# A change to a kernel

A Trainium2 kernel in raw Bass. Each change is traced through the code before it is run; then its result is given, and at the end why.

## The inputs

From the reference program:

~~~python
D_MODEL = 1024
BATCH = 1
SEQ = 256
DEPTH = 1
N_HEADS = 8
HEAD_DIM = 64
ATTN_WIDTH = N_HEADS * HEAD_DIM
IDX_HEADS = 8
IDX_DIM = 64
TOPK_MAX = 256
Q_BLOCK = 128
CONV_CH = 512
CONV_WIDTH = 31
D_FF = -(-8 * D_MODEL // (3 * 256)) * 256
N_MOD = 6
EPS = 1e-6
CHUNK = 64
N_MEM = 256
ROPE_THETA = 10000.0
NEG = -1e30
A_HEADS = 4
A_DK = 64
A_DV = 2 * A_DK
A_QK_W = A_HEADS * 2 * A_DK
A_WIDTH = A_HEADS * A_DV
B_HEADS = 8
B_DH = 64
B_WIDTH = B_HEADS * B_DH
B_LEFT_CHUNKS = 8
B_MAX_REL = 256
X_HEADS = 4
X_DH = D_MODEL // X_HEADS
D_FF_2 = -(-(8 * D_MODEL) // (3 * 256)) * 256
OFF_QA = 0
OFF_KA = OFF_QA + A_QK_W
OFF_VA = OFF_KA + A_QK_W
OFF_QB = OFF_VA + A_WIDTH
OFF_KB = OFF_QB + B_WIDTH
OFF_VB = OFF_KB + B_WIDTH
OFF_GA = OFF_VB + B_WIDTH
OFF_GB = OFF_GA + D_MODEL
IN_COLS = OFF_GB + D_MODEL
_drawn_inputs = setup_inputs
def setup_inputs(seed=0):
    out = dict(first_inputs(seed))
    for name, value in second_inputs(seed + 1).items():
        if name != "x":
            out[name + "_2"] = value
    return out
def setup_inputs(seed=0):
    import zlib
    import numpy as np
    out = dict(_drawn_inputs(seed))
    spreads = {}
    factors = {'norm_mix_g': 4.509,
     'b_dw': 6.16,
     'conv_ln_g': 8.0,
     'conv_ln_b': 8.0,
     'norm_ffn_g': 7.095,
     'lam_q1_2': 8.0,
     'lam_k1_2': 3.133,
     'rel_bias_2': 7.682,
     'norm_cross_g_2': 8.0,
     'norm_mem_g_2': 7.19,
     'lam_q2_2': 3.784,
     'lam_k2_2': 2.764,
     'norm_ffn_g_2': 8.0}
    for name, (base, spread) in spreads.items():
        noise = np.random.default_rng([zlib.crc32(name.encode()), seed]).standard_normal(out[name].shape)
        drawn = base * np.exp(spread * noise) if base else spread * noise
        out[name] = __import__('jax').numpy.asarray(drawn.astype(out[name].dtype))
    for name, factor in factors.items():
        out[name] = (out[name] * factor).astype(out[name].dtype)
    return out
~~~

## The kernel

This version passes the check below. Parts that the changes do not touch are left out, as marked.

~~~python
from contextlib import ExitStack
import concourse.bass as bass
from concourse import mybir
from concourse.alu_op_type import AluOpType as ALU
F32 = mybir.dt.float32
F32R = mybir.dt.float32r
ACT = mybir.ActivationFunctionType
AX_X = mybir.AxisListType.X
P = 128
SEQ = 256
TT = SEQ // P
D = 1024
KD = D // P
W = 512
DFF = 2816
KF = DFF // P
GW = 256
NSLAB_FF = DFF // GW
EPS = 1e-6
HEADS, DH = 8, 64
TOPK = 64
# ... lines 22 to 27 stand in the diff
PIECE = 1024
RAW = 4
RING = 4
IN1 = 5192
IN2 = 5120
C_Q, C_K, C_V, C_QI, C_KI, C_WI, C_U, C_GA, C_GB = 0, 512, 1024, 1536, 2048, 2112, 2120, 3144, 4168
E_QA, E_KA, E_VA, E_QB, E_KB, E_VB, E_GA, E_GB = 0, 512, 1024, 1536, 2048, 2560, 3072, 4096
SMALL = C_U - C_KI
LATE_SLOT = (2, 4, 0, 1)
IN1_COLS = (C_U, C_U + W, C_QI, C_Q, C_K, C_V, C_GA, C_GA + W, C_GB, C_GB + W)
IN2_COLS = (E_QB, E_KB, E_QA, E_KA, E_VB)
def constants(np):
    parts = {}
    i = np.arange(P)
    parts["ident"] = np.eye(P)
    parts["ones"] = np.ones((P, P))
    parts["half"] = np.full((P, KD), -0.5)
    parts["mean512"] = np.full((P, P), 1.0 / 512)
    rel = i[None, :] - i[:, None]
    parts["rel"] = np.concatenate([rel - P, rel], 1) * 8.0
    parts["causal"] = np.concatenate([np.zeros((P, P)), np.where(rel <= 0, 0.0, NEG)], 1)
    late = (i[None, :] // 64) > (i[:, None] // 64)
    parts["chunk"] = np.concatenate([np.zeros((P, P)), np.where(late, -8e30, 0.0)], 1)
    inv = 1.0 / (10000.0 ** (np.arange(0, 64, 2, dtype=np.float32) / np.float32(64)))
    ang = np.arange(SEQ, dtype=np.float32)[:, None] * inv.astype(np.float32)[None, :]
    cos, sin = np.cos(ang).astype(np.float32), np.sin(ang).astype(np.float32)
    parts["cos"] = np.concatenate([cos, cos], 1).reshape(TT, P, 64).transpose(1, 0, 2).reshape(P, TT * 64)
    parts["sin"] = np.concatenate([-sin, sin], 1).reshape(TT, P, 64).transpose(1, 0, 2).reshape(P, TT * 64)
    at, n = {}, 0
    for name, a in parts.items():
# ... lines 58 to 64 stand in the diff
P_PA, U_PA = 41, 11
P_PC, U_PC = 45, 13
P_OUT1, U_OUT1 = 49, 15
P_FI1, U_FI1 = 57, 17
P_FO1, U_FO1 = 101, 17
P_K0, U_K0 = 123, 19
P_IN2, U_IN2 = 127, 20
P_UB, U_UB = 175, 32
P_UA, U_UA = 179, 34
P_OUT2, U_OUT2 = 183, 36
P_CQ, U_CQ = 193, 38
P_V1, U_V1 = 191, 39
P_CQ1, U_CQ1 = 199, 40
P_CO, U_CO = 203, 41
P_FI2, U_FI2 = 211, 43
P_FO2, U_FO2 = 255, 43
P_END = 277
def block_of(p):
# ... lines 83 to 87 left out
    return 2 * b + (b < 2)
def native(p):
    return NATIVE_FIRST <= p <= NATIVE_LAST
def split_count(p):
    return p - min(max(p - NATIVE_FIRST, 0), NATIVE_LAST + 1 - NATIVE_FIRST)
def slot_freed(p):
    return max(q for q in range(p) if not native(q) and split_count(q) == split_count(p) - RING) + 1
N_H1, N_H2, N_FINAL1, N_M2, N_CR, N_F2, N_FINAL2 = range(7)
F_OF = {N_H1: 0, N_H2: 1, N_M2: 2, N_CR: 3, N_F2: 4}
V_MIX, V_FFN, V_MIX2, V_CROSS, V_MEM, V_FFN2, V_CLG, V_CLB, V_BDW, V_SUB, V_ADA = \
    0, 8, 16, 24, 32, 40, 48, 52, 56, 60, 61
V_ROWS = V_ADA + 48
FILL = (2,) + (1,) * 14 + (0,)
ADA_AT = (0, 1, 2, 7, 8, 9, 10, 11)
MIXED = (("h", E_VA), ("k", W), ("h", E_GA), ("h", E_GA + W), ("h", E_GB), ("h", E_GB + W), ("v", 0))
FILL2 = (1,) * 24
AHEAD2 = (0,) * 2 + (1,) * 22
ROPE = (((0, 0), (0, 1)), ((0, 2), (1, 0)), ((1, 1), (1, 2)))
# ... lines 106 to 112 stand in the diff
def build(nc, a, out):
    import numpy as np
    table, cols = constants(np)
    const_dram = nc.inline_tensor(table, name="shape_constants")
    cursor = [16512]
    def region(nbytes):
        at = cursor[0]
        cursor[0] += (nbytes + 31) // 32 * 32
        return at
    def sb(name, shape, dtype=F32, at=None):
        n = 4
        for s in shape[1:]:
            n *= s
        return nc.alloc_sbuf_tensor_at(name, shape, dtype, offset=region(n) if at is None else at)
    raw = sb("raw_weights", [P, RAW, BLK])
    w_hi = sb("w_hi", [P, RING, PIECE], F32R)
    w_lo = sb("w_lo", [P, RING, PIECE], F32R)
    a_hi = sb("a_hi", [P, KD, SEQ], F32R)
    a_lo = sb("a_lo", [P, KD, SEQ], F32R)
    x = sb("x_residual", [P, TT, D])
    z_at = region(2 * KF * SEQ * 4)
    z = sb("z_projected", [P, TT, IN1], at=z_at)
    xs_z = sb("scaled_rows_early", [P, TT, D], at=z_at)
    ada_start = [sb(f"ada_start{n}", [P, BLK], at=z_at + 8192 * (n + 1)) for n in range(4)]
    f_hi = sb("ff_hi", [P, KF, SEQ], F32R, at=z_at)
    f_lo = sb("ff_lo", [P, KF, SEQ], F32R, at=z_at + KF * SEQ * 4)
    f_at = region(KD * SEQ * 4)
    f_h1 = sb("feature_rows_early", [P, KD, SEQ], at=f_at)
    mem_hi = sb("mem_hi", [P, KD, SEQ], F32R, at=f_at)
    m_at = region(KD * SEQ * 4)
    mem_lo = sb("mem_lo", [P, KD, SEQ], F32R, at=m_at)
    ada_start += [sb("ada_start4", [P, BLK], at=m_at), sb("ada_start5", [P, BLK], at=f_at)]
    g_at = region(2 * D * 4)
    g_mix = sb("gate_mix_rows", [P, D], at=g_at)
# ... lines 147 to 153 stand in the diff
        return const[:, c0 + lo:(c1 if hi is None else c0 + hi)]
    ident, ones, mean512 = C("ident"), C("ones"), C("mean512")
    vt = sb("vectors_T", [P, V_ROWS])
    modT = sb("modulation_T", [P, 48])
    gain1 = sb("gain_h1", [P, KD])
    gain2 = sb("gain_h2", [P, KD])
    taps = sb("conv_taps_T", [P, CG, TAPS])
    stat = sb("row_stats", [P, 64])
    d_stat = sb("component_stats", [P, 32])
    top8 = sb("top8", [P, 8])
    wi_s = sb("index_weights", [P, TT, HEADS])
    lam = sb("lambda_parts", [P, 4, 64])
    kiT = sb("kiT", [P, SEQ])
    u_at = region(24576)
    xs_u = sb("scaled_rows", [P, TT, D], at=u_at)
    f_u = sb("feature_rows", [P, KD, SEQ], at=u_at + 8192)
    ada_raw = sb("ada_raw", [P, 2, BLK], at=u_at)
    vec_rows = sb("vector_rows", [P, P], at=u_at + 16384)
    ada_tail = sb("ada_tail", [P, BLK], at=u_at + 16384)
    tap_rows = sb("tap_rows", [TAPS, W], at=u_at + 16384 + 512)
    qT = sb("qT", [P, CG, SEQ], at=u_at)
    kT = sb("kT", [P, CG, SEQ], at=u_at + 4096)
    qiT = sb("qiT", [P, CG, SEQ], at=u_at + 8192)
    conv_in = sb("conv_in", [P, CG, PAD + SEQ], at=u_at + 14336)
    conv_out = sb("conv_out", [P, CG, SEQ], at=u_at + 14336 + 4576)
    conv_sq = sb("conv_sq", [P, CG, SEQ], at=u_at + 8192)
    qaT = sb("qaT", [P, CG, SEQ], at=u_at)
    kaT = sb("kaT", [P, CG, SEQ], at=u_at + 4096)
    qbT = sb("qbT", [P, CG, SEQ], at=u_at + 8192)
    kbT = sb("kbT", [P, CG, SEQ], at=u_at + 12288)
    rel_rows = sb("rel_bias_rows", [P, HEADS, SEQ], at=u_at + 16384)
    mem_rows = sb("mem_rows", [P, TT, D], at=u_at + 16384)
    k0_rows = sb("key_rows_first", [P, TT, W], at=u_at + 8192)
    qxT = sb("qxT", [P, KD, SEQ], at=u_at)
    qx_rows = sb("qx_rows", [P, TT, D], at=u_at + 8192)
    w_at = region(13 * 1024)
# ... lines 190 to 197 left out
    conv_hi = sb("conv_hi", [P, CG, SEQ], F32R, at=z_at + C_QI * 4)
    conv_lo = sb("conv_lo", [P, CG, SEQ], F32R, at=z_at + (IN1 + C_QI) * 4)
# ... lines 200 to 202 left out
    assert cursor[0] <= 229344, cursor[0]
    y_rows = z[:, :, C_V:C_V + W]
    y2_rows = z[:, :, W:2 * W]
    k_rows = mem_v = z[:, :, E_QB:E_QB + D]
    merged = z[:, :, 0:D]
# ... lines 208 to 212 left out
    hi_ready, lo_ready, piece_used = S("hi_ready"), S("lo_ready"), S("piece_used")
# ... lines 214 to 217 left out
    final_landed = S("final_landed")
# ... lines 219 to 231 left out
    sem = Named()
# ... lines 233 to 282 left out
    def _(sp):
        sp.dma_start(c_cols[:], a["c"].rearrange("o (k p) -> p (o k)", p=P), allow_slow_non_contiguous=True).then_inc(sem["c_landed"], 16)
        early = cols["half"][1]
        sp.dma_start(const[:, 0:early], const_dram[:, 0:early]).then_inc(sem["const_landed"], 16)
        rows = [("norm_mix_g", V_MIX, 8), ("norm_ffn_g", V_FFN, 8), ("norm_mix_g_2", V_MIX2, 8),
                ("norm_cross_g_2", V_CROSS, 8), ("norm_mem_g_2", V_MEM, 8), ("norm_ffn_g_2", V_FFN2, 8),
                ("conv_ln_g", V_CLG, 4), ("conv_ln_b", V_CLB, 4), ("b_dw", V_BDW, 4), ("subln_g_2", V_SUB, 1),
                ("b_ada", V_ADA, 48)]
        for name, r, n in rows:
            sp.dma_start(vec_rows[r:r + n, :], a[name].rearrange("o (k p) -> (o k) p", p=P)).then_inc(small_landed, 16)
        sp.dma_start(tap_rows[:], a["w_dw"].rearrange("o t i c -> (o t i) c")).then_inc(small_landed, 16)
        sp.wait_ge(*ada_signal(1))
        sp.dma_start(x[:], a["x"].rearrange("o (t p) d -> p (o t) d", p=P)).then_inc(sem["x_landed"], 16)
        def load(b, src, wide=None, i=0, step=0):
            if b >= RAW:
                q = last_piece_of(b - RAW)
                if native(q):
                    sp.wait_ge(piece_used, q + 1)
                else:
                    sp.wait_ge(lo_ready, split_count(q) + 1 + i * step)
# ... lines 303 to 305 left out
            elif wide == "pair":
                dst = dst.rearrange("p (k h n) -> p k h n", k=4, h=2)
                sp.dma_start(dst[:, :, 1, :], src[1]).then_inc(second_landed[b % RAW], 16)
                dst, src = dst[:, :, 0, :], src[0]
            elif wide == "long":
                dst = dst.rearrange("p (k n) -> p k n", k=2)
                if pair_blocks(b):
                    sp.dma_start(dst[:, 1, :], src[:, 1, :]).then_inc(second_landed[b % RAW], 16)
                    dst, src = dst[:, 0, :], src[:, 0, :]
            else:
                dst = dst.rearrange("p (k n) -> p k n", k=4)
            sp.dma_start(dst, src).then_inc(raw_landed[b % RAW], 16)
        for j in range(2):
            sp.wait_ge(*ada_signal(6 + j))
            load(j, slab_src(w2["w_in"], 4 * j, IN1_COLS[0]))
        load(2, w2["w_in"].rearrange("(k p) n -> p k n", p=P)[:, :, C_KI:C_U], "small")
        load(3, slab_src(w2["w_in"], 0, IN1_COLS[1]))
        sp.dma_start(const[:, early:], const_dram[:, early:]).then_inc(sem["shapes_landed"], 16)
        load(4, slab_src(w2["w_in"], 4, IN1_COLS[1]))
# ... lines 325 to 331 stand in the diff
        for c in range(2):
            load(b + c, slab_src(w2["w_attn_proj"], 0, c * W))
        for c in range(2):
            load(b + 2 + c, slab_src(w2["w_conv_proj"], 0, c * W))
        b = 25
        for j in range(4):
            load(b + j, slab_src(w2["w_out"], 4 * (j // 2), (j % 2) * W))
        def load_ff(b, win, wout):
            for j in range(2):
                load(b + j, pair_src(win, 4 * j, 0), "pair")
            with sp.Fori(0, 5) as i:
                for j in range(4):
                    load(b + 2 + j, pair_src(win, 4 * (j % 2), i * 2 + (1 + j // 2)), "pair", i, 8)
            b += 22
            v = wout.rearrange("(k p) n -> p k n", p=P)
            for j in range(3):
                load(b + j, v[:, 2 * j:2 * j + 2, :], "long")
            with sp.Fori(0, 2) as i:
# ... lines 350 to 355 stand in the diff
        sp.wait_ge(sem["mem_turned"], 4)
        sp.wait_ge(sem["mem_sumsq"], TT)
        src = bass.AP(tensor=rb.tensor, offset=rb.offset + 1 + P, ap=[[1, P], [2 * SEQ + 1, HEADS], [1, SEQ]])
        sp.dma_start(rel_rows[:], src).then_inc(sem["rel_landed"], 16)
        for j in range(2):
            load(62 + j, slab_src(w2["w_ckv_2"], 4 * j, 0))
        for s, c in enumerate(IN2_COLS):
            for j in range(2):
                load(64 + 2 * s + j, slab_src(w2["w_in_2"], 4 * j, c))
        for m, (kind, c) in enumerate(MIXED):
            for j in range(2):
                load(74 + 2 * m + j, slab_src(w2["w_in_2" if kind == "h" else "w_ckv_2"], 4 * j, c + D * (kind == "v")))
        for n, name in ((88, "w_up_b_2"), (90, "w_up_a_2")):
            for c in range(2):
                load(n + c, slab_src(w2[name], 0, c * W))
        for j in range(4):
            load(92 + j, slab_src(w2["w_out_2"], 4 * (j // 2), (j % 2) * W))
        sp.wait_ge(sem["final1_done"], TT)
        sp.dma_start(final_g[:], a["norm_final_g_2"].partition_broadcast(P)).then_inc(final_landed, 16)
        for c in range(2):
            load(96 + 3 * c, slab_src(w2["w_ckv_2"], 4 * c, D + W))
# ... lines 377 to 380 left out
        load_ff(106, w2["w_gate_up_2"], w2["w_down_2"])
        for t in range(TT):
            for c in range(2):
                cs = slice(c * W, (c + 1) * W)
                sp.wait_ge(sem["result"], 2 * t + c + 1)
                sp.dma_start(out.rearrange("o (t p) d -> p (o t) d", p=P)[:, t, cs], x[:, t, cs]).then_inc(out_done, 16)
        sp.wait_ge(out_done, 16 * TT * 2)
    @block.gpsimd
    def _(pool):
        def gate_bias(m, g):
            pool.dma_start(g[:], a["b_ada"].rearrange("o n -> (o n)")[m * D:(m + 1) * D].partition_broadcast(P))\
                .then_inc(sem["gate_bias_landed"], 16)
        def ada_block(n):
            if n == 10:
                pool.wait_ge(ada_step, ada_count(4) + 1)
            elif n == 11:
                pool.wait_ge(ada_step, ada_count(4) + 4)
                pool.wait_ge(sem["vec_turned"], 1)
# ... lines 399 to 406 stand in the diff
            pool.wait_ge(nt["mean"], n + 1)
            pool.tensor_tensor(stat[:, 4:6], stat[:, 2:4], C("half", 0, 2), ALU.pow).then_inc(nt["rstd"], 1)
        for n in range(8):
            ada_block(n)
        pool.wait_ge(sem["const_landed"], 16)
        rstd(N_H1)
        pool.wait_ge(sem["columns_started"], 2)
        pool.wait_ge(ada_step, ada_count(1))
        pool.wait_ge(raw_landed[0], 16)
        for n in range(8, 10):
            ada_block(n)
        gate_bias(2, g_mix)
        for n in range(10, 12):
            ada_block(n)
        pool.wait_ge(nt["lo"], 4 * F_OF[N_H1] + 4)
        for n in range(12, 14):
# ... lines 423 to 429 stand in the diff
        pool.tensor_tensor(stat[:, 62:64], stat[:, 60:62], C("half", 0, TT), ALU.pow).then_inc(sem["ln_rstd"], 1)
        rstd(N_H2)
        pool.wait_ge(nt["lo"], 4 * F_OF[N_H2] + 4)
        for n in range(20, 24):
            ada_block(n)
        pool.wait_ge(sem["mem_mean"], 1)
        pool.tensor_tensor(stat[:, 52:54], stat[:, 50:52], C("half", 0, TT), ALU.pow).then_inc(sem["mem_rstd"], 1)
        rstd(N_FINAL1)
        rstd(N_M2)
        pool.wait_ge(sem["sub_mean"], 1)
        pool.tensor_tensor(stat[:, 24:32], stat[:, 16:24], C("half", 0, 8), ALU.pow).then_inc(sem["sub_rstd"], 1)
        rstd(N_CR)
        rstd(N_F2)
        for t in range(TT):
            pool.wait_ge(sem["final2_mean"], t + 1)
            pool.tensor_tensor(stat[:, 6 + t:7 + t], stat[:, 4 + t:5 + t], C("half", 0, 1), ALU.pow)\
                .then_inc(sem["final2_rstd"], 1)
    @block.tensor
    def _(pe):
# ... lines 449 to 453 left out
        def piece(p, u, j, n, i=0, kbase=0, norm=None, ready=None, hidden=None, pair=None, counted=True, free=None,
                  hi=a_hi, lo=a_lo, freed_by=None):
            if native(p):
                b, half = block_of(p)
# ... lines 458 to 469 left out
            for t in range(TT):
# ... lines 471 to 474 left out
                for kk in range(2):
                    kt = 2 * j + kk
                    ps = bank[2 * (u % 2 if pair is None else pair) + t][:]
                    if native(p):
                        w = raw[:, b % RAW, half * PIECE + kk * W:half * PIECE + (kk + 1) * W]
# ... lines 480 to 484 left out
            last.then_inc(piece_used, 1)
# ... lines 486 to 510 left out
        def turn4(b0, src_cols, src, done, n=CG):
# ... lines 512 to 541 left out
        for g in range(CG):
            last = pe.transpose(bank[3][:, P + g * TAPS:P + (g + 1) * TAPS], tap_rows[:, g * P:(g + 1) * P],
                                ident[0:TAPS, 0:TAPS])
# ... lines 545 to 561 left out
        pe.wait_ge(sem["vec_copied"], 2)
# ... lines 563 to 570 left out
        last.then_inc(piece_used, 1)
# ... lines 572 to 583 left out
        def logits(n0, n1):
            for n in range(n0, n1):
# ... lines 586 to 589 left out
                half = slice(64 * (h % 2), 64 * (h % 2) + 64)
                pe.matmul(bank[4 + n % 2][:, 0:keys], qiT[half, h // 2, t * P:(t + 1) * P], kiT[half, 0:keys],
# ... lines 592 to 595 left out
        for s in range(1, 6):
            for j in range(4):
# ... lines 598 to 614 left out
                elif (s, j) == (3, 1):
                    pe.wait_ge(sem["conv_in"], 2)
# ... lines 617 to 640 left out
        def attention(tag, q, k, v_cols, pv_banks, between, first):
            def scores(n):
                h, t = STEPS[n]
                keys = P * (t + 1)
                half = slice(64 * (h % 2), 64 * (h % 2) + 64)
                if n >= 2:
                    pe.wait_ge(*after(tag, "max", n - 1))
                pe.matmul(bank[4 + n % 2][:, 0:keys], q[half, h // 2, t * P:(t + 1) * P], k[half, h // 2, 0:keys],
# ... lines 649 to 659 left out
                pe.wait_ge(*after(tag, "pT", n + 1))
                for kt in range(t + 1):
                    last = pe.matmul(bank[pv_banks + t][:, h * DH:(h + 1) * DH], pT[:, n % 2, kt, :],
                                     z[:, kt, v_cols + h * DH:v_cols + (h + 1) * DH],
                                     start=(kt == 0), stop=(kt == t))
                last.then_inc(event(tag, "pv"), 1)
            first(scores)
            for n in range(len(STEPS)):
                turn_p(n)
                if n + 2 < len(STEPS):
                    scores(n + 2)
                between(n)
                if n >= 1:
                    values(n - 1)
            if tag == "a1_":
                hold(2, 7)
            values(len(STEPS) - 1)
        def gate_pieces(n):
# ... lines 678 to 684 stand in the diff
            last.then_inc(sem["ln_mean"], 1)
        def ln_sumsq():
            pe.wait_ge(sem["ln_square"], 1)
            for t in range(TT):
                for g in range(CG):
                    last = pe.matmul(bank[5][:, t:t + 1], conv_sq[:, g, t * P:(t + 1) * P], mean512[:, 0:1],
                                     start=(g == 0), stop=(g == CG - 1))
            last.then_inc(sem["ln_sumsq"], 1)
        def ln_spread():
            pe.wait_ge(sem["ln_diagonal"], 1)
            pe.matmul(bank[5][:, 0:SEQ], ones, conv_sq[:, 0, :], start=True, stop=True).then_inc(sem["ln_spread"], 1)
        def last_modulation(scores):
            scores(0)
            scores(1)
            piece(P_IN1 + 24, U_IN1 + 6, 0, 4, pair=1, free=U_IN1 + 5)
            evicted(5)
            piece(P_IN1 + 25, U_IN1 + 6, 1, 4, pair=1)
        pe.wait_ge(sem["relu_done"], 16)
# ... lines 703 to 708 left out
        def turn_merged(tag, half):
            pe.wait_ge(*after(tag, "merged", TT * (half + 1)))
            for g in (2 * half, 2 * half + 1):
# ... lines 712 to 739 left out
        def project(p, u, tag, turned=False, meanwhile=None):
# ... lines 741 to 745 left out
            for t in range(TT):
                for n in range(4):
# ... lines 748 to 759 left out
                    if t:
                        last.then_inc(piece_used, 1)
# ... lines 762 to 775 left out
        def feed_forward(p, u, norm, tag, gate_slot=None, last_one=False):
# ... lines 777 to 810 left out
            for kt in range(2):
                output(kt, 0, piece_used)
            for kt in range(2, split):
# ... lines 814 to 831 left out
                output(kt, 1, piece_used)
# ... lines 833 to 839 left out
            for kt in range(split, KF):
                output(kt, 1, piece_used)
# ... lines 842 to 891 left out
        def d_scores(n):
            h, t = DS[n]
            keys = P * (t + 1)
            for c in range(2):
# ... lines 896 to 898 left out
                half = slice(64 * c, 64 * c + 64)
                last = pe.matmul(bank[D_BANKS[m % len(D_BANKS)]][:, 0:keys], qaT[half, h, t * P:(t + 1) * P],
                                 kaT[half, h, 0:keys], start=True, stop=True)
# ... lines 902 to 948 left out
        def turn_q(half, b):
            for g in range(2):
                for kk in range(2):
                    kt = 4 * half + 2 * g + kk
# ... lines 953 to 1014 left out
    def _(act):
        def conv(p, n=1, i=0):
            for q in range(p, p + n):
                if native(q):
                    continue
                b, half = block_of(q)
# ... lines 1021 to 1024 left out
                if q >= RING:
                    act.wait_ge(piece_used, slot_freed(q) + i * 8)
                m = KD * SMALL if q == P_SMALL else PIECE
                act.activation(w_hi[:, slot, 0:m], raw[:, b % RAW, half * PIECE:half * PIECE + m], ACT.Copy)\
# ... lines 1029 to 1082 left out
        def slab_out(p, u, c, func, i=0, pair=None, scaled=False):
            for t in range(TT):
                if t == 0:
                    act.wait_ge(acc_done, u + 1 + i * 2)
                else:
                    act.wait_ge(piece_used, p + 1 + i * 8)
# ... lines 1089 to 1133 left out
        for t in range(TT):
            act.wait_ge(piece_used, P_SMALL + 1)
            act.activation(kiT[0:SMALL, t * P:(t + 1) * P], bank[2 * (U_SMALL % 2)][0:SMALL, t * P:(t + 1) * P], ACT.Copy)\
                .then_inc(acc_free[t], 1)
        for s in range(1, 6):
            for k in range(4):
                conv(P_IN1 + 4 * s + 4 + k)
                if (s, k) == (2, 2):
                    act.wait_ge(sem["pad_zeroed"], 1)
                    for g in range(2):
                        copy_pair(sem["conv_turned"], g + 1, conv_in[:, 2 * g:2 * g + 2, PAD:], 6 + g, sem["conv_in"])
# ... lines 1145 to 1200 left out
        for g in range(CG):
            last = act.activation(conv_in[:, g, 0:SEQ], conv_out[:, g, :], ACT.Silu,
                                  scale=vt[:, V_CLG + g:V_CLG + g + 1], bias=vt[:, V_CLB + g:V_CLB + g + 1])
            if g % 2:
                last.then_inc(sem["swish"], 1)
                act.wait_ge(sem["swish"], g // 2 + 1)
                act.activation(conv_hi[:, g - 1:g + 1, :], conv_in[:, g - 1:g + 1, 0:SEQ], ACT.Copy)\
# ... lines 1208 to 1210 left out
        def merged_hi(tag, half):
            for g in (2 * half, 2 * half + 1):
# ... lines 1213 to 1235 left out
        def feed_forward(p, u, tag, following, scaled=False):
            def silu(s, i=0):
                act.wait_ge(piece_used, p + 4 * s + 4 + i * 8)
# ... lines 1239 to 1260 left out
            else:
                for k in range(16):
# ... lines 1263 to 1270 left out
                    elif 3 <= k < 7:
                        g = k - 3
                        act.wait_ge(sem["mem_turned"], g + 1)
                        for kt in (2 * g, 2 * g + 1):
                            last = act.activation(mem_hi[:, kt, :], bank[4 + g][:, (kt % 2) * SEQ:(kt % 2 + 1) * SEQ],
                                                  ACT.Copy, scale=vt[:, V_MEM + kt:V_MEM + kt + 1])
# ... lines 1277 to 1282 left out
        features_x(N_M2, vt[:, V_MIX2:V_MIX2 + 8])
        conv(P_IN2 + 2)
        act.wait_ge(sem["mem_rstd"], 1)
        for t in range(TT):
            act.wait_ge(*((piece_used, P_K0 + 4) if t else (acc_done, U_K0 + 1)))
# ... lines 1288 to 1300 left out
        def mixed_slab_out(m):
# ... lines 1302 to 1305 left out
            for t in range(TT):
                if t == 0:
                    act.wait_ge(acc_done, U_IN2 + 5 + m + 1)
                else:
                    act.wait_ge(piece_used, P_IN2 + 20 + 4 * m + 4)
# ... lines 1311 to 1343 left out
        def gate_sigmoid(c0, half=None):
            for c in (c0, c0 + W) if half is None else (c0 + half * W,):
# ... lines 1346 to 1368 left out
        features_x(N_CR, vt[:, V_CROSS:V_CROSS + 8])
# ... lines 1370 to 1410 left out
        features_x(N_F2, vt[:, V_FFN2:V_FFN2 + 8])
# ... lines 1412 to 1421 left out
    def _(dve):
        def conv(p, n=1, i=0):
            for q in range(p, p + n):
                if native(q):
                    continue
                b, half = block_of(q)
# ... lines 1428 to 1430 left out
                dve.tensor_tensor(w_lo[:, slot, 0:m], raw[:, b % RAW, half * PIECE:half * PIECE + m],
# ... lines 1432 to 1434 left out
        def mean(n):
            dve.wait_ge(nt["sumsq"], TT * (n + 1))
            dve.tensor_scalar(stat[:, 2:4], stat[:, 0:2], 1.0 / D, EPS, ALU.mult, ALU.add).then_inc(nt["mean"], 1)
# ... lines 1438 to 1440 left out
        def features(n, f, gain, shift, first=None):
            fi = F_OF[n]
            def affine(g):
                dve.wait_ge(nt["turned"], 4 * fi + g + 1)
                for kk in range(2):
                    kt = 2 * g + kk
                    last = dve.tensor_scalar(f[:, kt, :], bank[4 + g][:, kk * SEQ:(kk + 1) * SEQ], gain[:, kt:kt + 1],
                                             shift[:, kt:kt + 1], ALU.mult, ALU.add)
# ... lines 1449 to 1482 left out
        def ada_ops(k0, slab, slot, k1=None):
            for k in range(k0, k0 + 2 if k1 is None else k1):
# ... lines 1485 to 1491 left out
                else:
                    dve.wait_ge(ada_step, ada_count(slab) + k - (pe_tiles(n - 1) if slab < 4 and k >= 4 else 0))
                    o = dve.scalar_tensor_tensor(out=slot, in0=w, scalar=c, in1=slot, op0=ALU.mult, op1=ALU.add)
# ... lines 1495 to 1497 left out
        for n in range(8):
# ... lines 1499 to 1504 left out
            elif n == 2:
                dve.wait_ge(sem["vec_turned"], 1)
                dve.tensor_copy(vt[:], bank[3][:, 0:V_ROWS]).then_inc(sem["vec_copied"], 1)
                dve.tensor_copy(taps[:].rearrange("p g k -> p (g k)"), bank[3][:, P:P + CG * TAPS]).then_inc(sem["vec_copied"], 1)
        dve.wait_ge(sem["ada_reduced"], 1)
        dve.wait_ge(sem["vec_copied"], 2)
        dve.tensor_tensor(modT[:, 0:16], bank[2][:, 0:16], vt[:, V_ADA:V_ADA + 16], ALU.add).then_inc(sem["mod_copied"], 1)
        dve.wait_ge(sem["mod_copied"], 1)
        dve.scalar_tensor_tensor(out=gain1[:], in0=modT[:, 8:16], scalar=1.0, in1=vt[:, V_MIX:V_MIX + 8],
                                 op0=ALU.add, op1=ALU.mult).then_inc(sem["gains"], 1)
        dve.wait_ge(sem["gains"], 1)
        features(N_H1, f_h1, gain1, modT[:, 0:8], P_FIRST)
        def rope(i, op):
# ... lines 1518 to 1532 left out
            else:
                dve.wait_ge(sem["rope_cos"], i + 1)
                dve.tensor_tensor(heads, heads, turned, ALU.add).then_inc(sem["rope_sum"], 1)
        def lambda_dots():
            dve.wait_ge(late_landed, 64)
            for c in range(2):
                dve.tensor_tensor_reduce(tmp_rows[:, 0, c * DH:(c + 1) * DH], lam[:, 2 * c, :], lam[:, 2 * c + 1, :],
                                         1.0, 0.0, ALU.mult, ALU.add, stat[:, 54 + c:55 + c]).then_inc(sem["lam_dots"], 1)
        def lambda_sum():
            dve.wait_ge(sem["lam_exp"], 1)
            dve.scalar_tensor_tensor(out=stat[:, 58:59], in0=stat[:, 56:57], scalar=0.8 - 0.6, in1=stat[:, 57:58],
                                     op0=ALU.add, op1=ALU.subtract).then_inc(sem["lambda"], 1)
        def band_step(n):
# ... lines 1546 to 1549 left out
            if t == 0:
                if n:
                    dve.wait_ge(*after("b_", "max", n))
                dve.scalar_tensor_tensor(out=bias_t[:], in0=rel_rows[:, h, ::-1], scalar=8.0, in1=C("chunk"),
                                         op0=ALU.mult, op1=ALU.add).then_inc(event("b_", "bias"), 1)
# ... lines 1555 to 1558 left out
            dve.tensor_tensor_reduce(s_work[:, n % 2, 0, 0:keys], bank[4 + n % 2][:, 0:keys], bias_t[:, SEQ - keys:],
                                     -DH ** -0.5, 3e38, ALU.add, ALU.min, stat[:, 32 + n % 2:33 + n % 2])\
                .then_inc(event("b_", "max"), 1)
        def project_slabs(p, u, n):
            for s in range(n):
# ... lines 1564 to 1580 left out
                dve.wait_ge(piece_used, p + 4 * s + 4)
                dve.tensor_scalar(z[:, 1, IN2_COLS[s]:IN2_COLS[s] + W], bank[2 * ((u + s) % 2) + 1][:],
                                  stat[:, 5:6], None, ALU.mult).then_inc(acc_free[1], 1)
        def gate_rows(n, g, b, done):
            dve.wait_ge(sem["ada_reduced"], n)
            for c in range(2):
                last = dve.tensor_tensor(g[:, c * W:(c + 1) * W], bank[b + c][:], g[:, c * W:(c + 1) * W], ALU.add)
            last.then_inc(done, 1)
        def modulation_columns(s, b):
            dve.wait_ge(sem["columns_summed"], s + 1)
            c = 24 + 4 * s
            dve.tensor_tensor(modT[:, c:c + 4], bank[b][:, 0:4], vt[:, V_ADA + c:V_ADA + c + 4], ALU.add)\
                .then_inc(sem["mod_copied"], 1)
        def index_scores(n0, n1):
            dve.wait_ge(sem["shapes_landed"], 16)
            for n in range(n0, n1):
                t, h = n // HEADS, n % HEADS
                keys = P * (t + 1)
                dve.wait_ge(sem["relu_done"], n + 1)
                if n:
                    dve.wait_ge(sem["score_step"], n)
                add = C("causal", SEQ - keys) if h == 0 else score[:, t, 0:keys]
                dve.scalar_tensor_tensor(out=score[:, t, 0:keys], in0=relu_t[:, n % 2, 0:keys], scalar=wi_s[:, t, h:h + 1],
# ... lines 1604 to 1619 stand in the diff
            dve.wait_ge(sem["score_step"], HEADS * (t + 1))
            for r in rounds:
                n = top_steps[0]
                if n:
                    dve.wait_ge(sem["top_step"], n)
                dve.max(top8[:], row).then_inc(sem["top_step"], 1)
                conv_taps(1)
                dve.wait_ge(sem["top_step"], n + 1)
                dve.match_replace(row, top8[:], row, TAKEN).then_inc(sem["top_step"], 1)
                conv_taps(taps_between - 1)
                top_steps[0] += 2
        def top_mask(t):
            keys = P * (t + 1)
            row = score[:, t, 0:keys]
            n = top_steps[0]
            dve.wait_ge(sem["top_step"], n)
            dve.tensor_scalar(row, row, -2e38, -8e30, ALU.is_gt, ALU.mult).then_inc(sem["top_step"], 1)
            conv_taps(1)
            dve.wait_ge(sem["top_step"], n + 1)
            dve.tensor_tensor(row, row, C("causal", SEQ - keys), ALU.add).then_inc(sem["top_step"], 1)
# ... lines 1640 to 1650 left out
        dve.memset(conv_in[:, :, 0:PAD], 0.0).then_inc(sem["pad_zeroed"], 1)
# ... lines 1652 to 1657 left out
        for s in range(2, 6):
            for k in range(4):
# ... lines 1660 to 1664 left out
                elif (s, k) == (3, 0):
                    dve.wait_ge(sem["conv_in"], 2)
# ... lines 1667 to 1698 left out
        def selected_bias(n):
# ... lines 1700 to 1703 left out
            dve.scalar_tensor_tensor(out=bias_t[:, 0:keys], in0=C("rel", SEQ - keys), scalar=2.0 ** -(h + 1),
                                     in1=score[:, t, 0:keys], op0=ALU.mult, op1=ALU.add).then_inc(event("a1_", "bias"), 1)
# ... lines 1706 to 1715 left out
        for n, (h, t) in enumerate(STEPS):
            keys = P * (t + 1)
            dve.wait_ge(*after("a1_", "scores", n + 1))
            dve.wait_ge(*after("a1_", "bias", n + 1))
            if n >= 2:
                dve.wait_ge(*after("a1_", "exp", n - 1))
            dve.tensor_tensor_reduce(s_work[:, n % 2, 0, 0:keys], bank[4 + n % 2][:, 0:keys], bias_t[:, 0:keys],
                                     -DH ** -0.5, 3e38, ALU.add, ALU.min, stat[:, 32 + n % 2:33 + n % 2])\
                .then_inc(event("a1_", "max"), 1)
            here = A1_TAPS[n] if n < len(A1_TAPS) else 0
            conv_taps(min(here, 1))
            if n + 1 < len(STEPS):
                selected_bias(n + 1)
            conv_taps(max(here - 1, 0))
            if n in LATE_TILES:
                late_products(LATE_TILES[n])
            for m in range(n - 1, n if n < len(STEPS) - 1 else n + 1):
                if m >= 1:
# ... lines 1734 to 1740 stand in the diff
            dve.wait_ge(*after(tag, "recip", 1))
            dve.wait_ge(*after(tag, "pv", n_steps))
            per = heads // len(banks_of(0))
            for k in range(len(banks_of(0))):
                for t in range(TT):
                    b = banks_of(t)[k]
                    r = stat[:, 36 + t * heads + k * per:36 + t * heads + (k + 1) * per]
                    o = dve.tensor_tensor(dst[:, t, k * W:(k + 1) * W].rearrange("p (h d) -> p h d", h=per),
                                          bank[b][:].rearrange("p (h d) -> p h d", h=per),
                                          r.unsqueeze(2).to_broadcast([P, per, W // per]), ALU.mult)
                    o.then_inc(done, 1)
        head_outputs("a1_", 16, HEADS, lambda t: [t], y_rows, sem["y1"])
        def unit(t, u, pieces):
            return (piece_used, pieces) if t else (acc_done, u + 1)
        def gate_out_rows(p1, u, c, c_a, b, ready):
            if ready is not None:
                dve.wait_ge(*ready)
            for t in range(TT):
# ... lines 1759 to 1761 left out
        def gated_second(p2, u, c_b, tag, ready=None, last=None):
            for c in range(2):
# ... lines 1764 to 1766 left out
                for t in range(TT):
# ... lines 1768 to 1771 left out
                    dve.tensor_tensor(z[:, t, c * W:(c + 1) * W], z[:, t, c * W:(c + 1) * W],
                                      z[:, t, c_b + c * W:c_b + (c + 1) * W], ALU.add).then_inc(event(tag, "merged"), 1)
# ... lines 1774 to 1777 left out
        def merged_lo(tag, half):
            for g in (2 * half, 2 * half + 1):
# ... lines 1780 to 1782 left out
        def residual(t, c, b, gate, done):
# ... lines 1784 to 1791 left out
            dve.tensor_tensor(xs, src, xs, ALU.add).then_inc(done, 1)
# ... lines 1793 to 1802 left out
        dve.tensor_tensor(conv_out[:], conv_out[:], bank[4][:, 0:SEQ].unsqueeze(1).to_broadcast([P, CG, SEQ]),
# ... lines 1804 to 1809 left out
        dve.tensor_tensor(conv_sq[:], conv_out[:], conv_out[:], ALU.mult).then_inc(sem["ln_square"], 1)
# ... lines 1811 to 1813 left out
        dve.tensor_scalar(stat[:, 60:62], bank[5][:, 0:TT], EPS, None, ALU.add).then_inc(sem["ln_var"], 1)
# ... lines 1815 to 1820 left out
        dve.tensor_tensor(conv_out[:], conv_out[:], bank[5][:, 0:SEQ].unsqueeze(1).to_broadcast([P, CG, SEQ]),
# ... lines 1822 to 1824 left out
        for g in range(2):
            dve.wait_ge(sem["conv_hi"], g + 1)
            dve.tensor_tensor(conv_lo[:, 2 * g:2 * g + 2, :], conv_in[:, 2 * g:2 * g + 2, 0:SEQ],
# ... lines 1828 to 1833 left out
        dve.scalar_tensor_tensor(out=stat[:, 2:4], in0=d_stat[:, 28:30], scalar=EPS, in1=d_stat[:, 30:32],
                                 op0=ALU.add, op1=ALU.add).then_inc(nt["mean"], 1)
# ... lines 1836 to 1838 left out
        dve.scalar_tensor_tensor(out=gain2[:], in0=modT[:, 32:40], scalar=1.0, in1=vt[:, V_FFN:V_FFN + 8],
                                 op0=ALU.add, op1=ALU.mult).then_inc(sem["gains"], 1)
# ... lines 1841 to 1845 left out
        def final_half(t):
            dve.wait_ge(sem["final2_squares"], 2 * t + 2)
            dve.tensor_scalar(stat[:, 4 + t:5 + t], stat[:, 2 * t:2 * t + 1], stat[:, 2 * t + 1:2 * t + 2], EPS,
                              ALU.add, ALU.add).then_inc(sem["final2_mean"], 1)
            if t == 0:
                dve.wait_ge(final_landed, 32)
            dve.wait_ge(sem["final2_rstd"], t + 1)
            for c in range(2):
                cs = slice(c * W, (c + 1) * W)
                dve.scalar_tensor_tensor(out=x[:, t, cs], in0=x[:, t, cs], scalar=stat[:, 6 + t:7 + t], in1=final_g[:, cs],
                                         op0=ALU.mult, op1=ALU.mult).then_inc(sem["result"], 1)
        def feed_forward(p, u, tag, gate, ada=None, scaled=False, last_one=False):
# ... lines 1858 to 1886 left out
            else:
                for k in range(16):
# ... lines 1889 to 1892 left out
                    if 3 <= k < 7:
                        g = k - 3
                        dve.wait_ge(sem["mem_hi"], g + 1)
                        for kt in (2 * g, 2 * g + 1):
                            last = dve.scalar_tensor_tensor(
                                out=mem_lo[:, kt, :], in0=bank[4 + g][:, (kt % 2) * SEQ:(kt % 2 + 1) * SEQ],
                                scalar=vt[:, V_MEM + kt:V_MEM + kt + 1], in1=mem_hi[:, kt, :],
                                op0=ALU.mult, op1=ALU.subtract)
                        last.then_inc(sem["mem_lo"], 1)
                    elif k == 8:
                        dve.wait_ge(sem["mem_sumsq"], TT)
                        dve.tensor_scalar(stat[:, 50:52], stat[:, 48:50], 1.0 / D, EPS, ALU.mult, ALU.add)\
# ... lines 1905 to 1919 left out
        def final_norm(n, landed, done):
            mean(n)
            dve.wait_ge(final_landed, landed)
            dve.wait_ge(nt["rstd"], n + 1)
            for t in range(TT):
                dve.scalar_tensor_tensor(out=x[:, t, :], in0=x[:, t, :], scalar=stat[:, 4 + t:5 + t], in1=final_g[:],
# ... lines 1926 to 1930 left out
        features_x(N_M2, vt[:, V_MIX2:V_MIX2 + 8], P_IN2 + 1, 2)
# ... lines 1932 to 1943 left out
        def d_max(n):
# ... lines 1945 to 1949 left out
            for c in range(2):
                dve.tensor_tensor_reduce(s_work[:, par, c, 0:keys], bank[D_BANKS[(2 * n + c) % len(D_BANKS)]][:, 0:keys],
                                         C("chunk", SEQ - keys), -DH ** -0.5, 3e38, ALU.add, ALU.min,
# ... lines 1953 to 1986 left out
        for t in range(TT):
            for h in range(4):
                r = z[:, t, h * P:(h + 1) * P]
                last = dve.tensor_tensor_reduce(tmp_rows[:, t, h * P:(h + 1) * P], r, r, 1.0, 0.0, ALU.mult, ALU.add,
# ... lines 1991 to 1993 left out
        dve.tensor_scalar(stat[:, 16:24], d_stat[:, 20:28], 1.0 / P, EPS, ALU.mult, ALU.add).then_inc(sem["sub_mean"], 1)
# ... lines 1995 to 2005 left out
        for g in range(2):
            dve.wait_ge(sem["y2_turned"], 3 + g)
            dve.tensor_scalar(f_u[:, 2 * g:2 * g + 2, :], two(4 + g), vt[:, V_SUB:V_SUB + 1], 1.0 - (0.8 - 0.6),
# ... lines 2009 to 2021 left out
        features_x(N_CR, vt[:, V_CROSS:V_CROSS + 8], P_CQ + 2, 1, P_CQ + 1)
        conv(P_CQ + 3, 3)
        dve.wait_ge(nt["rstd"], N_CR + 1)
        def query_out(p, c):
            dve.wait_ge(piece_used, p + 4)
# ... lines 2027 to 2034 left out
        dve.wait_ge(piece_used, P_CQ1)
# ... lines 2036 to 2069 left out
        features_x(N_F2, vt[:, V_FFN2:V_FFN2 + 8], P_FI2 + 2, 2, P_FI2 + 1)
# ... lines 2071 to 2073 left out
_INS = ["x", "c", "norm_mix_g", "w_in", "w_dw", "b_dw", "conv_ln_g", "conv_ln_b", "w_attn_proj", "w_conv_proj", "w_out",
        "norm_ffn_g", "w_ffn_in", "w_ffn_out", "w_ada", "b_ada", "norm_final_g", "mem_2", "norm_mix_g_2", "w_in_2",
# ... lines 2076 to 2078 left out
def kernel(**inputs):
# ... lines 2080 to 2088 left out
    out = nc.dram_tensor("out_x", (1, SEQ, D), F32, kind="ExternalOutput").ap()
# ... lines 2090 to 2092 left out
~~~

## The check

Each version is built for the chip and then run in the instruction-level simulator with its race detector on. The run must end, and the outputs must be finite and agree with the reference within bounds. A version can fail by a data race, a semaphore race, a deadlock, NaN or inf, wrong values, a read of memory that it has not written, or a refusal by the build. The simulator fills memory that was never written with NaN and refuses most reads of bytes that still belong to an earlier tile.

## Change 1, to the kernel above

~~~diff
--- before.py
+++ after.py
@@ -22,6 +22,7 @@
 TAPS = 31
 PAD = TAPS - 1
 CG = 4
+CG_DVE = 2
 NEG = -1e38
 TAKEN = -3e38
 BLK = 2048
@@ -58,7 +59,7 @@
         at[name] = (n, n + a.shape[1])
         n += a.shape[1]
     return np.ascontiguousarray(np.concatenate(list(parts.values()), 1).astype(np.float32)), at
-NATIVE_FIRST, NATIVE_LAST = 25, 34
+NATIVE_FIRST, NATIVE_LAST = 25, 24
 P_FIRST, U_FIRST = 0, 0
 P_SMALL, U_SMALL = 4, 1
 P_IN1, U_IN1 = 1, 1
@@ -106,7 +107,7 @@
 TURN_AT = (1, 2)
 LOOP_PIECES = sum(FILL2)
 AHEAD_PIECES = 4 + sum(AHEAD2)
-A1_TAPS = (1,) + (9,) * 10 + (7,)
+A1_TAPS = (1,) + (4,) * 8 + (3,)
 LATE_TILES = {11: 1, 12: 1, 13: 1, 14: 1, 15: 3}
 def filled(n, fill=FILL):
     return sum(fill[:max(n, 0)])
@@ -147,7 +148,9 @@
     g_ffn = sb("gate_ffn_rows", [P, D], at=g_at + D * 4)
     mem_kT = sb("mem_kT", [P, KD, SEQ], at=g_at)
     c_cols = sb("c_columns", [P, KD])
-    final_g = sb("final_gain_rows", [P, D])
+    final_at = region(D * 4)
+    final_g = sb("final_gain_rows", [P, D], at=final_at)
+    tap_products = sb("tap_products", [P, 4, SEQ], at=final_at)
     const = sb("constants", [P, table.shape[1]])
     def C(name, lo=0, hi=None):
         c0, c1 = cols[name]
@@ -325,7 +328,6 @@
         for s, c in enumerate(IN1_COLS[2:]):
             for j in range(2):
                 load(5 + 2 * s + j, slab_src(w2["w_in"], 4 * j, c))
-        sp.dma_start(final_g[:], a["norm_final_g"].partition_broadcast(P)).then_inc(final_landed, 16)
         for n, name in enumerate(("lam_q1_2", "lam_k1_2", "lam_q2_2", "lam_k2_2")):
             sp.dma_start(lam[:, n, :], a[name].rearrange("o d -> (o d)").partition_broadcast(P)).then_inc(late_landed, 16)
         b = 21
@@ -350,6 +352,7 @@
                 for j in range(4):
                     load(b + 3 + j, v[:, bass.ds(i * 8 + (6 + 2 * j), 2), :], "long", i, 8)
         sp.wait_ge(sem["conv_lo"], 2)
+        sp.dma_start(final_g[:], a["norm_final_g"].partition_broadcast(P)).then_inc(final_landed, 16)
         sp.dma_start(mem_rows[:], a["mem_2"].rearrange("o (t p) d -> p (o t) d", p=P)).then_inc(sem["mem_landed"], 16)
         load_ff(29, w2["w_ffn_in"], w2["w_ffn_out"])
         rb = a["rel_bias_2"].rearrange("o h r -> (o h) r")
@@ -399,8 +402,6 @@
                 pool.wait_ge(*ada_signal(9))
             elif n >= 12:
                 pool.wait_ge(ada_step, ada_count(n // 2 - 1) + 4 * (n % 2 + 1))
-            if n == 17:
-                pool.wait_ge(piece_used, NATIVE_LAST + 1)
             pool.dma_start(ada_buffer(n).rearrange("p (k n) -> p k n", k=4),
                            slab_src(w2["w_ada"], 4 * (n % 2), (n // 2) * W)).then_inc(ada_signal(n)[0], 16)
         def rstd(n):
@@ -423,7 +424,32 @@
             ada_block(n)
         pool.wait_ge(sem["wi_turned"], 1)
         pool.dma_start(kiT[DH:2 * DH, :], kiT[0:DH, :]).then_inc(sem["ki_doubled"], 16)
-        for n in range(14, 20):
+        for n in range(14, 18):
+            ada_block(n)
+        def conv_taps():
+            pool.wait_ge(sem["pad_zeroed"], 1)
+            pool.wait_ge(sem["conv_in"], 2)
+            pool.wait_ge(sem["vec_copied"], 2)
+            half = CG - CG_DVE
+            total = half * TAPS
+            for g in range(CG_DVE, CG):
+                pool.tensor_scalar(conv_out[:, g, :], conv_in[:, g, 0:SEQ], taps[:, g, 0:1],
+                                   vt[:, V_BDW + g:V_BDW + g + 1], ALU.mult, ALU.add).then_inc(sem["conv_done_pool"], 1)
+            for m in range(half, total + 1):
+                if m < total:
+                    g, k = CG_DVE + m % half, m // half
+                    if m >= half + 4:
+                        pool.wait_ge(sem["conv_done_pool"], m - 3)
+                    pool.tensor_scalar(tap_products[:, m % 4, :], conv_in[:, g, k:k + SEQ], taps[:, g, k:k + 1], None,
+                                       ALU.mult).then_inc(sem["conv_product"], 1)
+                if m > half:
+                    q = m - 1
+                    g = CG_DVE + q % half
+                    pool.wait_ge(sem["conv_product"], q - half + 1)
+                    pool.wait_ge(sem["conv_done_pool"], q - half + 1)
+                    pool.tensor_tensor(conv_out[:, g, :], conv_out[:, g, :], tap_products[:, q % 4, :], ALU.add)                        .then_inc(sem["conv_done_pool"], 1)
+        conv_taps()
+        for n in range(18, 20):
             ada_block(n)
         gate_bias(5, g_ffn)
         pool.wait_ge(sem["ln_var"], 1)
@@ -678,7 +704,8 @@
             for j in range(max(filled(n), 2), filled(n + 1)):
                 piece(P_IN1 + 24 + j, U_IN1 + 6 + j // 4, j % 4, 4, pair=1)
         def ln_mean():
-            pe.wait_ge(sem["conv_done"], CG * TAPS)
+            pe.wait_ge(sem["conv_done"], CG_DVE * TAPS)
+            pe.wait_ge(sem["conv_done_pool"], (CG - CG_DVE) * TAPS)
             pe.wait_ge(sem["shapes_landed"], 16)
             for g in range(CG):
                 last = pe.matmul(bank[4][:, 0:SEQ], mean512, conv_out[:, g, :], start=(g == 0), stop=(g == CG - 1))
@@ -1604,16 +1631,16 @@
                                          in1=add, op0=ALU.mult, op1=ALU.add).then_inc(sem["score_step"], 1)
         taps_done = [0]
         def conv_taps(n):
-            for m in range(taps_done[0], min(taps_done[0] + n, CG * TAPS)):
-                g, k = m % CG, m // CG
+            for m in range(taps_done[0], min(taps_done[0] + n, CG_DVE * TAPS)):
+                g, k = m % CG_DVE, m // CG_DVE
                 if k == 0:
                     dve.tensor_scalar(conv_out[:, g, :], conv_in[:, g, 0:SEQ], taps[:, g, 0:1],
                                       vt[:, V_BDW + g:V_BDW + g + 1], ALU.mult, ALU.add).then_inc(sem["conv_done"], 1)
                 else:
-                    dve.wait_ge(sem["conv_done"], m - CG + 1)
+                    dve.wait_ge(sem["conv_done"], m - CG_DVE + 1)
                     dve.scalar_tensor_tensor(out=conv_out[:, g, :], in0=conv_in[:, g, k:k + SEQ], scalar=taps[:, g, k:k + 1],
                                              in1=conv_out[:, g, :], op0=ALU.mult, op1=ALU.add).then_inc(sem["conv_done"], 1)
-            taps_done[0] = min(taps_done[0] + n, CG * TAPS)
+            taps_done[0] = min(taps_done[0] + n, CG_DVE * TAPS)
         top_steps = [0]
         def top_rounds(t, rounds, taps_between):
             row = score[:, t, 0:P * (t + 1)]
@@ -1734,7 +1761,7 @@
                     conv(P_IN1 + 28 + filled(m - 1), FILL[m - 1])
                 if m == 14:
                     late_products(3)
-        assert taps_done[0] == CG * TAPS, taps_done
+        assert taps_done[0] == CG_DVE * TAPS, taps_done
         def head_outputs(tag, n_steps, heads, banks_of, dst, done):
             dve.wait_ge(*after(tag, "exp", n_steps))
             dve.reciprocal(stat[:, 36:36 + TT * heads], stat[:, 36:36 + TT * heads]).then_inc(event(tag, "recip"), 1)
~~~

### Trace

1. The hunks, in order.
 - `CG_DVE = 2` is added.
 - `NATIVE_FIRST, NATIVE_LAST = 25, 24`: pieces 25 to 34 go through `w_hi`/`w_lo` instead of straight from `raw`.
 - `A1_TAPS`: fewer DVE taps per step.
 - `final_g` gets a named address, and `tap_products` [P,4,256] is placed on it.
 - The first `final_g` DMA moves behind `conv_lo` ≥ 2.
 - `ada_block` loses the wait on `piece_used` for n = 17.
 - Pool gets `conv_taps`, between ada blocks 17 and 18, with semaphores `conv_product` and `conv_done_pool`.
 - `ln_mean` waits on two counts.
 - DVE `conv_taps` and its assert use `CG_DVE`.

2. Native range. `native(p)` is now 25 <= p <= 24, never true. `split_count(p)` = p - min(max(p-25,0), 0) = p. `slot_freed(p)` finds q = p-4 and returns p-3: piece 29 waits `piece_used` ≥ 26, meaning piece 25 is consumed. `load` always takes the `lo_ready` branch, with `split_count(q)+1` = q+1, the number of lo conversions through q. Both `conv` functions skip only `native` pieces, so both rings now count every piece. The formulas agree.

3. Are 25 to 34 converted early enough on ACT and DVE? ACT's loop `conv(P_IN1 + 4 * s + 4 + k)` at s=5 gives 25 to 28, each freed by PE pieces 21 to 24. In DVE's step loop, `conv(P_IN1 + 28 + filled(m - 1), FILL[m - 1])` gives 29 and 30 at m=1 (step n=2), 31 at m=2, 32 at m=3. PE uses 25 and 26 in `last_modulation`, then `gate_pieces(1)` takes j=2, piece 27, and `gate_pieces(2)` piece 28. DVE step 4 converts 32 and needs piece 28, which PE issues in between(2). Before it PE needs scores(4), gated by max count 3, which is DVE step 2. No cycle. Piece 39 at m=10 followed the same recurrence before. DVE's conv lines inside its own s loop are left out.

4. DVE tap count. The old sum is 1+90+7 = 98 of 124, leaving 26 for the earlier `conv_taps` calls. The new sum is 1+32+3 = 36 of 62, again leaving 26, so the assert is met. With `CG_DVE`, m=2 is g=0, k=1 and waits `conv_done` ≥ 1, the init of g=0. The last, m=61, is g=1, k=30 and waits 60, the finish of m=59 for the same g. Groups 0 and 1 are complete at count 62.

5. Pool loop: half=2, total=62.
 - The inits of g=2, 3 raise `conv_done_pool` to 2.
 - m=2: product of g=2, k=1 into slot 2; no add, because m > half is false.
 - m=3: product g=3, k=1, slot 3; add q=2 waits `conv_product` ≥ 1 and `conv_done_pool` ≥ 1.
 - m=6: slot 2 is reused; the wait is `conv_done_pool` ≥ 3, and add q=2 brings the count to 3.
 - m=30: slot 2, last consumed by add q=26, whose count is 27 = m-3.
 - m=61: the last product, g=3, k=30, reads columns 30 to 285 of the 286.
 - m=62: add q=61 waits product count 60 and done count 60, then raises done to 62.
 Every product is waited on before its add, and every add before the next one on the same group. That meets the Trainium skill's GPSIMD warning that consecutive Pool instructions are no barrier between cores. Each semaphore has a single engine raising it.

6. Is each operand legal on Pool? `conv_in`, `conv_out`, `taps`, `vt` and `tap_products` are all SBUF F32; no PSUM appears. The two pointer scalars share F32. They are written by DVE before `vec_copied` reaches 2, and Pool waits for 2. The pad is covered by `pad_zeroed` ≥ 1 and the body by `conv_in` ≥ 2.

7. Overlaps of the Pool-written half. `conv_out` starts at u+18912; groups 2 and 3 cover u+20960 to u+23008. `ada_tail` covers u+16384 to u+24576. Could a reader of `ada_tail` still be running? The block 13 wait is `ada_count(5)+8`, and block 17 waits `ada_count(7)+8`; these are DVE completions past slab 5, whose last block is 11. Pool passes them before its taps. `tap_rows` ends at u+18944, below the Pool range, and `vec_rows` ends lower still. Which block uses `ada_tail` is in a left-out line; the extra n==11 wait on `vec_turned` points to block 11.

8. `tap_products` is 4*256*4 = 4096 bytes, exactly `final_g`'s D*4. Does the DMA overwrite a product still in use? The new `final_g` load follows `conv_lo` ≥ 2. That count follows `conv_hi`, swish and the normalisation of `conv_out`, which follow `ln_mean`, which waits `conv_done_pool` ≥ 62. The last add has read its product by then. `final_norm` waits `final_landed` and `final_half` waits 32; the first load still precedes the second, so the counts keep their meaning.

9. The removed wait at n=17. Without it, does block 17 land on live bytes? The remaining wait `ada_count(7)+8` covers consumption of block 15, two blocks back. The removed wait concerned `piece_used` 35, the end of the native pieces. The body of `ada_buffer` is left out, so whether block 17 lands on live bytes rests on the pattern of the remaining waits: n=16 waits `ada_count(7)+4`, block 14.

10. Can Pool's long stop before blocks 18 and 19 close a cycle? Its outside waits are `pad_zeroed`, `conv_in` (ACT at s=2, k=2) and `vec_copied`; none needs blocks 18 or 19 on the printed lines. DVE may stall in a late product waiting for block 18, and PE behind it, but the taps need neither to advance. `ln_mean` writes bank 4, a score bank, and DVE's use of its result comes after `head_outputs("a1_")`, so PE's new wait sits late. Blocks 16 and 17 need only slab 7. The later `ln_var` wait stays after 18 and 19, as before.

11. Readers of the Pool half. PE's `ln_mean` reads all four groups after both counts. DVE's in-place subtraction comes after the mean in bank 4, so the Pool writes reach it through `ln_mean`. ACT's later write of `conv_in` comes after that chain, and every Pool product that reads `conv_in` was waited on by an add counted in the 62. Splitting the fused multiply and add on Pool changes rounding at most.

12. Weighing. The riskiest new access is `tap_products` lying on `final_g`; the chain `conv_done_pool` → `ln_mean` → `conv_lo` → DMA closes it. Next come the slot reuse, closed by `conv_done_pool` ≥ m-3, and the dropped n=17 wait, closed by `ada_step` as far as printed. What remains is the left-out placement of conversions for pieces 25 to 28 on DVE and the buffers of late ada blocks. No printed line gives a failure, so a pass is forecast.

Verdict before the run: it passes the check (chance of passing: 80 in 100).

### Result

The version passed the check. It also gave the right result on a Trainium2 chip.

## Why change 1 passed

A near version was refused by the build:

~~~text
ValueError: I-611: Engine Pool is invalid for TensorScalarPtr instruction. Must be DVE. A scalar_tensor_tensor runs only on the Vector engine (DVE), and the compiler refuses the program. Use nc.vector.scalar_tensor_tensor
  line 2108, in kernel: build(nc, args, out)
  line 389, in build: @block.gpsimd
  line 442, in _: conv_taps()
  line 439, in conv_taps: pool.scalar_tensor_tensor(out=conv_out[:, g, :], in0=conv_in[:, g, k:k + SEQ], scalar=taps[:, g, k:k + 1],
~~~

From that version to this one:

~~~diff
--- before.py
+++ after.py
@@ -149,5 +149,7 @@
     mem_kT = sb("mem_kT", [P, KD, SEQ], at=g_at)
     c_cols = sb("c_columns", [P, KD])
-    final_g = sb("final_gain_rows", [P, D])
+    final_at = region(D * 4)
+    final_g = sb("final_gain_rows", [P, D], at=final_at)
+    tap_products = sb("tap_products", [P, 4, SEQ], at=final_at)
     const = sb("constants", [P, table.shape[1]])
     def C(name, lo=0, hi=None):
@@ -327,5 +329,4 @@
             for j in range(2):
                 load(5 + 2 * s + j, slab_src(w2["w_in"], 4 * j, c))
-        sp.dma_start(final_g[:], a["norm_final_g"].partition_broadcast(P)).then_inc(final_landed, 16)
         for n, name in enumerate(("lam_q1_2", "lam_k1_2", "lam_q2_2", "lam_k2_2")):
             sp.dma_start(lam[:, n, :], a[name].rearrange("o d -> (o d)").partition_broadcast(P)).then_inc(late_landed, 16)
@@ -352,4 +353,5 @@
                     load(b + 3 + j, v[:, bass.ds(i * 8 + (6 + 2 * j), 2), :], "long", i, 8)
         sp.wait_ge(sem["conv_lo"], 2)
+        sp.dma_start(final_g[:], a["norm_final_g"].partition_broadcast(P)).then_inc(final_landed, 16)
         sp.dma_start(mem_rows[:], a["mem_2"].rearrange("o (t p) d -> p (o t) d", p=P)).then_inc(sem["mem_landed"], 16)
         load_ff(29, w2["w_ffn_in"], w2["w_ffn_out"])
@@ -430,14 +432,21 @@
             pool.wait_ge(sem["vec_copied"], 2)
             half = CG - CG_DVE
-            for m in range(half * TAPS):
-                g, k = CG_DVE + m % half, m // half
-                if k == 0:
-                    pool.tensor_scalar(conv_out[:, g, :], conv_in[:, g, 0:SEQ], taps[:, g, 0:1],
-                                       vt[:, V_BDW + g:V_BDW + g + 1], ALU.mult, ALU.add).then_inc(sem["conv_done_pool"], 1)
-                else:
-                    pool.wait_ge(sem["conv_done_pool"], m - half + 1)
-                    pool.scalar_tensor_tensor(out=conv_out[:, g, :], in0=conv_in[:, g, k:k + SEQ], scalar=taps[:, g, k:k + 1],
-                                              in1=conv_out[:, g, :], op0=ALU.mult, op1=ALU.add)\
-                        .then_inc(sem["conv_done_pool"], 1)
+            total = half * TAPS
+            for g in range(CG_DVE, CG):
+                pool.tensor_scalar(conv_out[:, g, :], conv_in[:, g, 0:SEQ], taps[:, g, 0:1],
+                                   vt[:, V_BDW + g:V_BDW + g + 1], ALU.mult, ALU.add).then_inc(sem["conv_done_pool"], 1)
+            for m in range(half, total + 1):
+                if m < total:
+                    g, k = CG_DVE + m % half, m // half
+                    if m >= half + 4:
+                        pool.wait_ge(sem["conv_done_pool"], m - 3)
+                    pool.tensor_scalar(tap_products[:, m % 4, :], conv_in[:, g, k:k + SEQ], taps[:, g, k:k + 1], None,
+                                       ALU.mult).then_inc(sem["conv_product"], 1)
+                if m > half:
+                    q = m - 1
+                    g = CG_DVE + q % half
+                    pool.wait_ge(sem["conv_product"], q - half + 1)
+                    pool.wait_ge(sem["conv_done_pool"], q - half + 1)
+                    pool.tensor_tensor(conv_out[:, g, :], conv_out[:, g, :], tap_products[:, q % 4, :], ALU.add)                        .then_inc(sem["conv_done_pool"], 1)
         conv_taps()
         for n in range(18, 20):
~~~

Two places could break. The first is legality on Pool. The near version issued `pool.scalar_tensor_tensor(...)` for each tap after a group's first, and the build refused it: that instruction "runs only on the Vector engine (DVE)". The rule comes from the message. This version spells the tap as `pool.tensor_scalar(... None, ALU.mult)` into `tap_products`, then `pool.tensor_tensor(... ALU.add)`; the build accepted both.

The split creates the second place: a product buffer with four slots, placed on `final_g`. Slot reuse is held by `pool.wait_ge(sem["conv_done_pool"], m - 3)`: at m=6 it waits for 3, the add of q=2, which read slot 2. Each add waits `conv_product` ≥ q-1 and `conv_done_pool` ≥ q-1, so its product and the previous sum of the same group are complete. The Trainium skill's GPSIMD page warns of a core reading partitions that a different core wrote in the preceding Pool instruction. Every operand here covers partitions 0 to 127, so each core reads back its own partitions and that page alone does not require these waits; a version without them was not run.

The shared bytes are held by moving the gain load behind `sp.wait_ge(sem["conv_lo"], 2)`. That count follows the layer norm, and `ln_mean` waits for all 62 Pool increments. Had the load stayed early, its bytes and the products would likely have collided; not run. The near version kept `final_g` alone and its early load, which its build never got to test.

The trace in hindsight. The forecast was right. Step 6 took up legality and step 8 decided the overlay; step 5 closed the slot reuse with correct counts (m=6 waits 3, m=30 waits 27, m=62 waits for 60). Step 6 listed memory, dtype and writers but did not name the instruction forms Pool accepts; the build's acceptance settles that. Steps 3, 7 and 9 rested on left-out lines: the DVE conversions of pieces 25 to 28, which block uses `ada_tail`, and the body of `ada_buffer`. The simulator pass settles those doubts for the checker, and the correct chip run agrees.

To carry over. When elementwise work moves from the Vector engine to Pool, check that each instruction form is accepted there. If a fused form is split, check the temporary's slot-reuse wait and every other user of its bytes.
